# A change to a kernel

A Trainium2 kernel in Tile for eight cores. Each change is traced through the code before it is run; then its result is given, and at the end why.

## The inputs

From the reference program:

~~~python
D_MODEL = 1024
BATCH = 1
SEQ = 256
DEPTH = 2
D_MIX = D_MODEL
GLA_HEADS = 4
GLA_DV = 64
GLA_DK = GLA_DV // 2
GLA_GATE_RANK = 16
GLA_TAU = 16.0
GLA_CHUNK = 64
CONV_CH = D_MIX // 4
CONV_WIDTH = 31
SWA_Q_HEADS = 8
SWA_KV_HEADS = 2
SWA_HEAD_DIM = 64
SWA_WINDOW = 128
SWA_BLOCK = 128
D_FF = 2816
RMS_EPS = 1e-6
LN_EPS = 1e-5
kernel_name = "hybrid_gla_conformer_swa_macaron"
_drawn_inputs = setup_float32
def setup_float32(seed: int = 0) -> dict:
    key = jax.random.key(0)
    ks = jax.random.split(key, 16)
    f32 = jnp.float32
    d_in = sum(_in_proj_widths())
    nrm = lambda k, shape, scale: jax.random.normal(k, shape, f32) * scale
    return {
        "x": jax.random.normal(ks[0], (BATCH, SEQ, D_MODEL), f32),
        "norm_g": 1.0 + nrm(ks[1], (DEPTH, 6, D_MODEL), 0.05),
        "ffn_w_gate": nrm(ks[2], (DEPTH, 2, D_MODEL, D_FF), D_MODEL ** -0.5),
        "ffn_w_up": nrm(ks[3], (DEPTH, 2, D_MODEL, D_FF), D_MODEL ** -0.5),
        "ffn_w_down": nrm(ks[4], (DEPTH, 2, D_FF, D_MODEL), D_FF ** -0.5),
        "w_in": nrm(ks[5], (DEPTH, D_MODEL, d_in), D_MODEL ** -0.5),
        "gla_w_gate2": nrm(ks[6], (DEPTH, GLA_GATE_RANK, GLA_HEADS * GLA_DK), GLA_GATE_RANK ** -0.5),
        "gla_b_gate": nrm(ks[7], (DEPTH, GLA_HEADS * GLA_DK), 0.1),
        "gla_norm_g": 1.0 + nrm(ks[8], (DEPTH, GLA_HEADS, GLA_DV), 0.05),
        "conv_w": nrm(ks[9], (DEPTH, CONV_WIDTH, CONV_CH), CONV_WIDTH ** -0.5),
        "conv_b": nrm(ks[10], (DEPTH, CONV_CH), 0.02),
        "conv_ln_g": 1.0 + nrm(ks[11], (DEPTH, CONV_CH), 0.05),
        "conv_ln_b": nrm(ks[12], (DEPTH, CONV_CH), 0.02),
        "swa_sinks": nrm(ks[13], (DEPTH, SWA_Q_HEADS), 0.5),
        "w_out": nrm(ks[14], (DEPTH, D_MIX, D_MODEL), D_MIX ** -0.5),
    }
def setup_float32(seed=0):
    import zlib
    import numpy as np
    out = dict(_drawn_inputs(seed))
    spreads = {}
    factors = {'conv_ln_b': 4.034}
    for name, (base, spread) in spreads.items():
        noise = np.random.default_rng([zlib.crc32(name.encode()), seed]).standard_normal(out[name].shape)
        drawn = base * np.exp(spread * noise) if base else spread * noise
        out[name] = __import__('jax').numpy.asarray(drawn.astype(out[name].dtype))
    for name, factor in factors.items():
        out[name] = (out[name] * factor).astype(out[name].dtype)
    return out
def setup_inputs():
    return {k: jnp.asarray(v).astype(jnp.bfloat16) for k, v in setup_float32(0).items()}
~~~

## The kernel

This version passes the check below. Parts that the changes do not touch are left out, as marked.

~~~python
import numpy as np
import ml_dtypes
from concourse import mybir
import concourse.bass as bass
BF = mybir.dt.bfloat16
F32 = mybir.dt.float32
AF = mybir.ActivationFunctionType
OP = mybir.AluOpType
AX8 = ("core_a", "core_b", "hbm")
AX4 = ("core_a", "core_b")
G8 = [list(range(8))]
CH = [(0, 128), (128, 128), (256, 96)]
PREF = {}
LNS = 2.0 ** -64
LNB = 64 * float(np.log(2.0)) - 3e-4
SYNC = mybir.DependencyInfo(mybir.DependencyClass.Sync, mybir.DependencyReason.DATA)
def input_shard_spec():
    return {
        "ffn_w_gate": (None, None, None, AX8),
        "ffn_w_up": (None, None, None, AX8),
        "ffn_w_down": (None, None, AX8, None),
        "gla_w_gate2": (None, None, AX4),
        "gla_b_gate": (None, AX4),
        "gla_norm_g": (None, AX4, "hbm"),
        "conv_w": (None, None, AX8),
        "conv_b": (None, AX8),
        "conv_ln_g": (None, AX8),
        "conv_ln_b": (None, AX8),
        "swa_sinks": (None, AX8),
    }
def _tables():
    t = np.arange(128)
    mid = 16 * (t // 16) + 7
    blk = np.arange(8)
    le = lambda a, b: (a[:, None] <= b[None, :]).astype(np.float32)
    tk = le(t, 16 * blk + 7)[:, :, None] - le(t, t)[:, None, :]
    tk = tk * (t[None, None, :] < 16 * (blk + 1)[None, :, None])
    tq = le(t, t) - le(t, mid)
    tb = le(t, t)
    ts = (t[:, None] > t[None, :]).astype(np.float32)
    four = np.arange(128)[:, None]
    grp = (four == t[None, :] // 32).astype(np.float32)
    off = np.where((four < 4) & (four != t[None, :] // 32), -30000.0, 0.0)
    cst = np.concatenate([tk.reshape(128, 1024) / -16, tq / -16, tb / -16, ts / -16, le(t, t), grp, off], axis=1)
# ... lines 45 to 48 left out
    bias = np.stack([np.where(ok, (2.0 ** -(h + 1)) * dist, 1e30) for h in range(8)])
    sel = np.zeros((32, 4, 8), np.float32)
    for s in range(4):
        for g in range(8):
            sel[4 * g + s, s, g] = 1
    eye = np.zeros((128, 32), np.float32)
    eye[t, t % 32] = 1
    first = np.concatenate([np.eye(128), eye, np.pad(sel.reshape(32, 32), ((0, 96), (0, 0)))], axis=1)
# ... lines 57 to 60 left out
    def __init__(self, eng, run, outs, ins, dur):
        self.eng, self.run, self.outs, self.ins, self.dur = eng, run, outs, ins, dur
def _is_ap(x):
    return hasattr(x, "tensor") and hasattr(x, "ap")
def _box(ap):
    d = ap.ap
    ps = max(d[0][0], 1)
    p0, f0 = divmod(ap.offset, ps)
    f1 = f0 + sum((n - 1) * st for st, n in d[1:]) + 1
    if "PSUM" in str(ap.space).upper() or ".PS" in str(ap.space).upper():
        return (ap.tensor.name, 0, 128, 0, 1 << 30)
    return (ap.tensor.name, p0, p0 + d[0][1], f0, f1)
def _free(ap):
    n = 1
    for _, c in ap.ap[1:]:
        n *= c
    return n
class Rec:
    def __init__(self, key, eng):
        self.key, self.e, self.idle = key, eng, None
    def __getattr__(self, name):
        fn = getattr(self.e, name)
        key = self.key
        def call(*a, **k):
            aps = [x for x in a if _is_ap(x)] + [x for n, x in k.items() if _is_ap(x) and n != "accum_out"]
            outs, ins = [aps[0]], aps[1:]
            if "accum_out" in k:
                outs.append(k["accum_out"])
            if name == "tensor_tensor_reduce":
                outs.append(ins.pop())
            n = max(_free(x) for x in (outs[0], *ins)) if key != "PE" else _free(outs[0])
            fast = 1.0
            if key == "DVE":
                vs = [x for x in (*outs, *ins) if _free(x) > 1]
                flat = all(_box(x)[4] != 1 << 30 and x.ap[-1][0] == 1 for x in vs)
                half = all("16" in str(x.dtype) for x in vs)
                if flat and name in ("tensor_scalar", "tensor_copy"):
                    fast = 4.0 if half else 2.0
                elif flat and half and name == "tensor_tensor":
                    fast = 2.0
            wide = 0.05 if ins and _box(ins[0])[4] == 1 << 30 else 0.093
            dur = {"PE": max(0.028, n / 1950), "ACT": wide + n / 1200, "DVE": 0.065 + n / 960 / fast, "POOL": 0.3 + n * 0.0007}[key]
            if key == "ACT":
                dur += 0.093 * (("accum_out" in k) + any(_is_ap(k.get(x)) for x in ("scale", "bias")))
            if key == "PE" and "float32" in str(ins[0].dtype):
                dur *= 4
            if key == "DVE":
                dur += 0.065 * any(_is_ap(x) and _free(x) == 1 and n > 1 for x in (*a[2:], *k.values()))
            op = Op(key, lambda: fn(*a, **k), [_box(x) for x in outs], [_box(x) for x in ins], dur)
            if key == "PE":
                op.cols = n * ins[0].shape[0] / 128
                up = lambda v: 32 if v <= 32 else 64 if v <= 64 else 128
                op.mode = (up(ins[0].shape[0]), up(aps[0].shape[0]), op.ins[0][1], op.outs[0][1])
            if key == "PE" and k.get("start") and len(aps[0].shape) == 2 and aps[0].shape[1] <= 128 and self.idle is not None:
                m, w = aps[0].shape
                op.fill = w
                op.dummy = lambda: fn(aps[0], lhsT=self.idle[:, 0:m], rhs=self.idle[:, 0:w], start=True, stop=True)
            return op
        return call
def urgent(g, p):
    r = None
    while True:
        try:
            it = g.send(r)
        except StopIteration as e:
            return e.value
        if isinstance(it, list):
            it[0].bonus = p
        elif hasattr(it, "eng"):
            it.bonus = p
        r = yield it
class Send:
    bonus = 0.0
    def __init__(self, run, dst, src, kind):
        self.run, self.eng, self.kind = run, "POOL", kind
        self.outs, self.ins, self.dur = [_box(dst)], [_box(src)], 0.06
class Load:
    eng, bonus, outs, ins = "SP", 0.0, (), ()
    def __init__(self, run, gap):
        self.run, self.gap = run, gap
class Sched:
    PHASE = 8.7
    LAT = {"PE": 0.2, "ACT": 0.145, "DVE": 0.13, "POOL": 0.15, "DMA": 0.0}
    def __init__(self):
        self.loads, self.last, self.busy = [], (-1.0, None), {}
        self.free = {"SP": 0.0, "PE": 0.0, "ACT": 0.0, "DVE": 0.0, "POOL": 0.0}
        self.w, self.r, self.alias, self.label = {}, {}, {}, {}
        self.dma, self.mode, self.warm = 0.0, None, 0.0
    def _hits(self, table, box):
        for b, t, e in table.get(self.alias.get(box[0], box[0]), ()):
            if b[1] < box[2] and box[1] < b[2] and b[3] < box[4] and box[3] < b[4]:
                yield t, e
    def load(self, ap, dur, arrive=None):
        if arrive is None:
            self.free["SP"] += 0.45
            self.dma = max(self.dma, self.free["SP"] + 0.6) + dur
            arrive = self.dma + 0.9
        self.w.setdefault(_box(ap)[0], []).append((_box(ap), arrive, "DMA"))
    def ready(self, ops, eng):
        t = 0.0
        for op in ops:
            for b in op.ins:
                for end, e in self._hits(self.w, b):
                    if not (eng == "PE" and e == "PE"):
                        t = max(t, end + self.LAT[e])
                if b[4] == 1 << 30:
# ... lines 167 to 175 left out
    def note(self, op, end, eng=None):
        eng = eng or op.eng
        for table, boxes in ((self.w, op.outs), (self.r, op.ins)):
            for b in boxes:
                q = table.setdefault(self.alias.get(b[0], b[0]), [])
                q[:] = [x for x in q if x[0] != b][-40:]
                q.append((b, end, eng))
    def pref(self, op):
        if not op.outs:
            return 0.0
        nm = op.outs[0][0]
        return PREF.get(self.label.get(nm, nm), 0.0)
    def start(self, item):
        ops = item if isinstance(item, list) else [item]
        e = ops[0].eng
        return max(self.ready(ops, e), self.free[e])
    def rate(self, t):
        return 1950 if self.busy.get(int((t + self.PHASE) / 3.4133) - 1, 0) >= 3060 else 1200
    def count(self, t, cols):
        k = int((t + self.PHASE) / 3.4133)
        self.busy[k] = self.busy.get(k, 0) + cols
    def emit(self, item, t):
        ops = item if isinstance(item, list) else [item]
        if ops[0].eng == "PE" and ops[0].dummy is not None:
            w, f = ops[0].fill, max(self.free["PE"] + 0.1, self.warm)
            while True:
                d = max(0.028, w / self.rate(f))
                if f + d > t - 0.25 - 0.1 * (t - self.free["PE"]):
                    break
                ops[0].dummy()
                self.count(f, w)
                f += d
        for op in ops:
            if isinstance(op, Send):
                self.free["POOL"] = t + op.dur
                go = t + 0.45
                d = 0.73 if op.kind else 0.37
                while self.loads and self.loads[0] <= go:
                    self.dma = max(self.dma, self.loads.pop(0)) + 0.55
                go = max(go, self.dma)
# ... lines 216 to 226 left out
            else:
                d = op.dur
                if op.eng == "PE":
                    if self.rate(t) < 1900:
                        d *= 1.62
# ... lines 232 to 242 left out
    def go(self, gens):
        live = [dict(g=g, item=None, kids=None, par=None, pr=i) for i, g in enumerate(gens)]
        for x in list(live):
            self.step(x, None, live)
        while live:
            best = None
            for x in live:
                if callable(x["item"]) and x["item"]():
                    self.step(x, None, live)
                    best = 0
                    break
                if x["item"] is None or callable(x["item"]):
                    continue
                st = self.start(x["item"])
                it = x["item"]
                op = it[0] if isinstance(it, list) else it
                k = (st - op.bonus - self.pref(op), x["pr"])
                if best is None or k < best[0]:
                    best = (k, x)
            if best == 0:
                continue
            assert best is not None, "stuck"
            x = best[1]
            st = self.start(x["item"])
            self.step(x, self.emit(x["item"], st), live)
# ... lines 268 to 291 left out
def kernel(tc, ins, outs):
    nc = tc.nc
    V, A, P, T, S = nc.vector, nc.scalar, nc.gpsimd, nc.tensor, nc.sync
# ... lines 295 to 303 left out
    ):
        turn = [0]
        def ps(shape, name):
            turn[0] += 1
            return pp.tile(shape, F32, name=name, tag=f"b{turn[0] % 2}{turn[0] // 2 % 4}", bufs=1)
        def tmp(shape, dt, name, bufs=2):
            return tp.tile(shape, dt, name=name, tag=name, bufs=bufs)
        sch = Sched()
        V_, A_, P_, T_ = Rec("DVE", V), Rec("ACT", A), Rec("POOL", P), Rec("PE", T)
        def ld(o, i, dur):
            S.dma_start(out=o, in_=i)
            sch.load(o, dur)
        ng = wp.tile([96, 128], BF, name="ng")
        A.dma_start(out=ng[:], in_=ins["norm_g"].rearrange("l i (c p) -> (l i c) p", p=128))
        sch.load(ng[:], 0, 4.0)
        A.preload_act_table_set("natural_log_exp_and_others")
        pid = S.partition_id()
        xn = [tp.tile([128, 1024], BF, name=f"xn{h}", tag=("xna", "xb2")[h], bufs=1) for h in range(2)]
        ld(xn[0][:], x_d[0, 0:128, :], 0.76)
        first = wp.tile([128, 192], BF, name="first")
        ld(first[:], first_d[:, :], 0.14)
        sch.warm = sch.dma + 1.0
        ld(xn[1][:], x_d[0, 128:256, :], 0.76)
        ident, eye4, selc = first[:, 0:128], first[:, 128:160], first[0:32, 160:192]
        wg, wu, wd, wd2 = {}, {}, {}, {}
        loads = {}
        def ffn_tiles(f):
            wg[f] = wp.tile([128, 8, 352], BF, name=f"wg{f}")
            wu[f] = wp.tile([128, 8, 352], BF, name=f"wu{f}")
            wd[f] = wp.tile([128, 2, 1024], BF, name=f"wd{f}")
            wd2[f] = wp.tile([96, 1024], BF, name=f"we{f}")
        def ffn_loads(f):
            l, j = f // 2, f % 2
            gd = ins["ffn_w_gate"][l, j].rearrange("(k p) f -> p k f", p=128)
            ud = ins["ffn_w_up"][l, j].rearrange("(k p) f -> p k f", p=128)
            dd = ins["ffn_w_down"][l, j]
            r = []
            for k in range(0, 8, 2):
                r.append((wg[f][:, k:k + 2, :], gd[:, k:k + 2, :]))
                r.append((wu[f][:, k:k + 2, :], ud[:, k:k + 2, :]))
            for c in range(2):
                r.append((wd[f][:, c, :], dd[128 * c:128 * c + 128, :]))
            r.append((wd2[f][:], dd[256:352, :]))
            return r
# ... lines 348 to 354 left out
        xo = wp.tile([32, 1024], BF, name="xo")
# ... lines 356 to 358 left out
        for l in range(2):
            wa.append(wp.tile([128, 8, 112], BF, name=f"wa{l}"))
            wm.append(wp.tile([128, 8, 128], BF, name=f"wm{l}"))
            wr.append(wp.tile([128, 8, 2, 4, 32], BF, name=f"wr{l}"))
            wn.append(wp.tile([128, 8, 160], BF, name=f"wn{l}"))
            wo.append(wp.tile([128, 1024], BF, name=f"wo{l}"))
        def mix_loads(l):
            wi = ins["w_in"][l].rearrange("(k p) f -> p k f", p=128)
            h, q = pid // 2, pid // 4
            seg = lambda off, n: wi[:, :, bass.ds(off, n)]
            r = [
                (wr[l][:, :, 0, 0, :], seg(h * 32 + 128, 32)),
                (wr[l][:, :, 1, 0, :], seg(h * 32, 32)),
                (wa[l][:, :, 96:112], wi[:, :, 768:784]),
                (wa[l][:, :, 64:96], seg(pid * 32 + 512, 32)),
                (wa[l][:, :, 32:64], seg(pid * 32 + 1040, 32)),
                (wa[l][:, :, 0:32], seg(pid * 32 + 784, 32)),
                (wm[l][:, :, 0:64], seg(pid * 64 + 1296, 64)),
                (wm[l][:, :, 64:128], seg(q * 64 + 1808, 64)),
                (wn[l][:, :, 0:64], seg(q * 64 + 1936, 64)),
                (wn[l][:, :, 64:96], seg(pid * 32 + 256, 32)),
                (wn[l][:, :, 96:128], seg(h * 128 + 288 - pid * 32, 32)),
            ]
            wod = ins["w_out"][l]
            r.append((wo[l][0:32, :], wod[bass.ds(pid * 32, 32), :]))
            r.append((wo[l][32:64, :], wod[bass.ds(pid * 32 + 256, 32), :]))
            r.append((wo[l][64:128, :], wod[bass.ds(pid * 64 + 512, 64), :]))
            return r
        def mix_fix(l, P=P):
            r = []
            for j in range(2):
                r.append(P.tensor_copy(wr[l][:, :, j, 1:4, :], wr[l][:, :, j, 0:1, :].broadcast_to([128, 8, 3, 32])))
            r.append(P.tensor_copy(wn[l][:, :, 128:160], wr[l][:, :, 0, 0, :]))
            return r
        cst = wp.tile([128, 1792], BF, name="cst")
        tk, tqb, tsuf, cmask = cst[:, 0:1024], cst[:, 1024:1280], cst[:, 1280:1408], cst[:, 1408:1536]
        grp, off = cst[:, 1536:1664], cst[:, 1664:1792]
        swb = wp.tile([128, 256], BF, name="swb")
        cw = wp.tile([32, 2, 32], BF, name="cw")
        V.memset(cw[:], 0.0)
        P.dma_start(out=cw[0:31, :, :], in_=ins["conv_w"].rearrange("l w c -> w l c"))
        pvb = wp.tile([64, 8], BF, name="pvb")
        P.dma_start(out=pvb[0:32, 0:2], in_=ins["gla_norm_g"].rearrange("l a p -> p (l a)"))
        P.dma_start(out=pvb[32:64, 2:4], in_=ins["conv_b"].rearrange("l p -> p l"))
        P.dma_start(out=pvb[32:64, 4:6], in_=ins["conv_ln_g"].rearrange("l p -> p l"))
        P.dma_start(out=pvb[32:64, 6:8], in_=ins["conv_ln_b"].rearrange("l p -> p l"))
        snb = wp.tile([128, 2], BF, name="snb")
        P.dma_start(out=snb[:], in_=ins["swa_sinks"].rearrange("l a -> (l a)").partition_broadcast(128))
        g2 = wp.tile([128, 2, 32], BF, name="g2")
        P.dma_start(out=g2[32:48, :, :], in_=ins["gla_w_gate2"].rearrange("l k f -> k l f"))
        P.dma_start(out=g2[48:49, :, :], in_=ins["gla_b_gate"].rearrange("l f -> (l f)").rearrange("(a l f) -> a l f", a=1, l=2))
        ld(swb[:], bias_d[bass.ds(pid, 1)].rearrange("a p f -> (a p) f"), 0.2)
        ld(cst[:], cst_d[:, :], 1.4)
        ones = wp.tile([128, 128], BF, name="ones")
        V.memset(ones[:], 1.0 / 1024)
        one1 = wp.tile([128, 32], BF, name="one1")
        V.memset(one1[:], 1.0)
        o64 = wp.tile([64, 32], BF, name="o64")
        V.memset(o64[:], 1.0 / 64)
        onf = wp.tile([128, 32], F32, name="onf")
        V.memset(onf[:], 1.0 / 4096)
        gl = []
        for h in range(2):
            gl.append(wp.tile([128, 128], BF, name=f"gl{h}"))
            P.memset(gl[h][32:64, :], 1.0)
        U = []
        for l in range(2):
            U.append(wp.tile([128, 288], BF, name=f"U{l}"))
            P.memset(U[l][:], 0.0)
        gn = wp.tile([128, 12, 8], F32, name="gn")
        xr = [wp.tile([128, 8, 16], F32, name=f"xr{h}") for h in range(2)]
        h0 = [wp.tile([128, 8, 128], BF, name=f"h0{h}") for h in range(2)]
        pv = wp.tile([64, 8], F32, name="pv")
        sn = wp.tile([128, 2], F32, name="sn")
        nb = wp.tile([64, 2], F32, name="nb")
        V.memset(nb[0:32, :], 0.0)
        fft = [[wp.tile([128, 257], F32, name=f"ff{l}{h}") for h in range(2)] for l in range(2)]
        wkt = [wp.tile([64, 256], BF, name=f"kt{l}") for l in range(2)]
        dg = [wp.tile([128, 8, 32], BF, name=f"dg{l}") for l in range(2)]
        hT = {}
        def bc(g, n):
            return g.unsqueeze(2).broadcast_to([128, 8, n])
        r1 = [wp.tile([128, 8, 128], BF, name=f"ra{i}") for i in range(12)]
        r2 = [wp.tile([128, 8, 128], BF, name=f"rb{i}") for i in range(10)]
        rs = [wp.tile([128, 256], F32, name=f"rs{i}") for i in range(4)]
        fin = [wp.tile([128, 1024], BF, name=f"fin{i}") for i in range(2)]
        queue = []
        queue += mix_loads(0) + ffn_loads(1) + mix_loads(1) + ffn_loads(2) + ffn_loads(3)
        nfix = {14: 0, 39: 1}
        sent = [0]
        with tc.collective(
            replica_groups=G8,
            shared_outs=[t[:] for t in r1 + r2 + rs + fin],
            sems=28,
        ) as cc:
            sem = iter(cc.sems)
            def loader():
                def run(last):
                    if sent[0] >= 39 and done[0] < 2 or sent[0] >= 50 and done[1] < 2:
                        return None
                    o, i = queue.pop(0)
                    d = S.dma_start(out=o, in_=i)
                    tc.add_manual_dep(d.ins, last[1].ins.name, SYNC, reason="paced")
                    sent[0] += 1
                    return o
                while queue:
                    k = sent[0]
                    yield Load(run, 0.6 if k < 14 else 1.4)
                    if sent[0] > k and sent[0] in nfix:
                        for op in mix_fix(nfix[sent[0]], P_):
                            yield op
                        fixed.append(1)
            def exch(dst, src, big=True, **kw):
                def run():
                    s = next(sem)
                    inc = cc.remote_dma_broadcast_einops(dst, src, remote_sem=s, **kw)
                    cc.wait_inc(s, inc, acquire=[dst])
                return Send(run, dst, src, big)
            def half(h):
                fl = set()
                need = lambda k: (lambda: k in fl)
                def tmp(shape, dt, name, bufs=1):
                    t = tp.tile(shape, dt, name=name, tag=f"{name}{h}", bufs=bufs)
                    sch.alias[_box(t[:])[0]] = sch.label[_box(t[:])[0]] = f"{name}{h}"
                    return t
                def ps(i, shape, name):
                    t = pp.tile(shape, F32, name=name, tag=f"b{h}{i}", bufs=1)
                    sch.alias[_box(t[:])[0]] = f"b{h}{i}"
                    sch.label[_box(t[:])[0]] = f"{name}{h}"
                    return t
                def sigm(t, shape, name, rows=slice(None)):
                    e = tmp(shape, F32, name)
                    yield A_.activation(e[rows], t, AF.Exp, scale=-1.0)
                    yield A_.activation(e[rows], e[rows], AF.Ln, scale=LNS, bias=LNS)
                    yield A_.activation(e[rows], e[rows], AF.Exp, scale=-1.0, bias=-LNB)
                    return e
                def rsqrt(out, in_, name):
                    n, p0 = in_.shape[-1], in_.shape[0]
                    t = tmp([128, n], F32, name)
                    yield A_.activation(t[0:p0], in_, AF.Ln, bias=1e-6)
                    yield A_.activation(out, t[0:p0], AF.Exp, scale=-0.5)
                def banks():
                    return [ps(i, [128, n, 128], "d" + "abc"[i]) for i, n in ((0, 3), (1, 3), (2, 2))]
                def push(D, dst):
                    snd = tmp([128, 8, 8, 16], BF, "snd")
                    for i, d in enumerate(D):
                        o = snd[:, :, 3 * i:min(3 * i + 3, 8), :].rearrange("p s c t -> p c s t")
                        v = d[:].rearrange("p c (s t) -> p c s t", t=16)
                        op = V_.tensor_copy(o, v) if i == 1 else A_.activation(o, v, AF.Copy)
                        op.outs = [(f"part{h}{i}", 0, 128, 0, 1)]
                        yield op
                    e = exch(dst[:], snd[:].rearrange("p s c t -> p s (c t)"), rearrange="R P S F -> S P R F")
                    e.ins = [(f"part{h}{i}", 0, 128, 0, 1) for i in range(3)]
                    yield e
                def ffn(f, dst):
# ... lines 514 to 517 left out
                    G = {}
                    def pe():
                        for nm, w, bs in (("g", wg[f], (0, 1)), ("u", wu[f], (2, 3))):
                            for i, cs in enumerate(((0, 1), (2,))):
                                p_ = G[nm, i] = ps(bs[i], [128, 2, 128], nm)
                                for c in cs:
                                    o, m = CH[c]
                                    yield [T_.matmul(p_[0:m, c - cs[0], :], lhsT=w[:, k, o:o + m], rhs=rhs(k), start=k == 0, stop=k == 7) for k in range(8)]
                                fl.add((nm, i))
                    def sil(i, cs):
                        n, m = len(cs), slice(0, CH[cs[-1]][1])
                        yield need(("g", i))
                        t = tmp([128, n, 128], F32, f"ft{i}")
                        s_ = yield from sigm(G["g", i][m, 0:n], [128, n, 128], f"ff{i}", m)
                        yield V_.tensor_tensor(t[m], s_[m], G["g", i][m, 0:n], OP.mult)
                        yield need(("u", i))
                        yield V_.tensor_tensor(act[m, cs[0]:cs[-1] + 1, :], t[m], G["u", i][m, 0:n], OP.mult)
                        fl.add(("a", i))
                    def down():
                        yield need(("a", 0))
                        D = banks()
                        mm = lambda c, j: T_.matmul(
                            D[c // 3][:, c % 3, :],
                            lhsT=wd[f][:, j, 128 * c:128 * c + 128] if j < 2 else wd2[f][:, 128 * c:128 * c + 128],
                            rhs=act[0:CH[j][1], j, :], start=j == 0, stop=j == 2)
                        cs = [range(3 * i, min(3 * i + 3, 8)) for i in range(3)]
                        yield need(("a", 1))
                        for r in cs:
                            yield [mm(c, j) for c in r for j in range(3)]
                        G["d"] = D
# ... lines 548 to 550 left out
                def post(src, gi, last, dst):
                    x = xr[h]
                    if h == 0 and gi % 6 == 3:
                        yield lambda: gi // 6 in st_
                    Sa, Sb = ps(2, [128, 8, 16], "S_"), ps(3, [128, 2, 16], "ss")
                    S_, ss, s2 = Sa[:], Sb[:, 0, :], Sb[:, 1, :]
                    yield [T_.matmul(S_.rearrange("p c t -> p (c t)"), lhsT=ident, rhs=src[:, r, :], start=r == 0, stop=r == 7) for r in range(8)]
                    sq = tmp([128, 8, 16], BF, "sq")
                    yield A_.activation(sq[:], S_, AF.Square)
                    gs = tmp([128, 8, 16], F32, "gs")
                    yield V_.tensor_tensor(gs[:], S_, bc(gn[:, gi, :], 16), OP.mult)
                    yield [T_.matmul(ss, lhsT=ones[:], rhs=sq[:, c, :], start=c == 0, stop=c == 7) for c in range(8)]
                    rr = tmp([128, 16], F32, "rr")
                    yield from rsqrt(rr[:], ss, "lr")
                    t = tmp([128, 8, 16], F32, "pt_")
                    yield V_.tensor_tensor(t[:], gs[:], rr[:].unsqueeze(1).broadcast_to([128, 8, 16]), OP.mult)
                    if last:
                        xb = tmp([128, 8, 16], BF, "xb")
                        yield V_.tensor_tensor(xb[:], x[:], t[:], OP.add)
                        da, db = ps(0, [128, 4, 128], "da"), ps(1, [128, 4, 128], "db")
                        fo = tmp([16, 1024], BF, "fo")
                        for i, d in enumerate((da, db)):
                            yield [T_.matmul(d[0:16, c, :], lhsT=xb[:, 4 * i + c, :], rhs=ident, start=True, stop=True) for c in range(4)]
                        yield A_.activation(fo[:, 0:512], da[0:16].rearrange("p c t -> p (c t)"), AF.Copy)
                        yield V_.tensor_copy(fo[:, 512:1024], db[0:16].rearrange("p c t -> p (c t)"))
                        yield exch(fin[h][:], fo[:], repeat="R p f -> S (R p) f")
                        S.dma_start(out=out_d[0, 128 * h:128 * h + 128, :], in_=fin[h][:])
                        return
                    yield V_.tensor_tensor(x[:], x[:], t[:], OP.add)
                    sq2 = tmp([128, 8, 16], BF, "sq2")
                    yield A_.activation(sq2[:], x[:], AF.Square)
                    gx = tmp([128, 8, 16], F32, "gx")
                    yield P_.tensor_tensor(gx[:], x[:], bc(gn[:, gi + 1, :], 16), OP.mult)
                    yield [T_.matmul(s2, lhsT=ones[:], rhs=sq2[:, c, :], start=c == 0, stop=c == 7) for c in range(8)]
                    r2_ = tmp([128, 16], F32, "r2_")
                    yield from rsqrt(r2_[:], s2, "l2")
                    hs = tmp([128, 8, 16], BF, "hs")
                    e = yield V_.tensor_tensor(hs[:], gx[:], r2_[:].unsqueeze(1).broadcast_to([128, 8, 16]), OP.mult)
                    yield exch(dst[:], hs[:].rearrange("p c t -> p (c t)"), repeat="R P F -> S P R F")
                    v = dst[:].rearrange("p r (c t) -> p r c t", t=16)
                    hT[h] = lambda k: v[:, :, k, :]
                    hT[h, "r"] = v
                def mixer(l, dst, rst):
                    fl.clear()
                    yield lambda: len(fixed) > l
                    rhs, src = hT[h], hT[h, "r"]
                    lo, t0 = 256 - 128 * (h + 1), 128 * h
                    c32 = slice(32, 64)
                    oc = tmp([128, 128], BF, "oc")
                    zc, zz = tmp([64, 128], F32, "zc"), tmp([64, 128], F32, "zz")
                    G = {}
                    def proj(p_, w):
                        return [T_.matmul(p_, lhsT=w(k), rhs=rhs(k), start=k == 0, stop=k == 7) for k in range(8)]
                    rp = lambda j: (lambda k: wr[l][:, k, j].rearrange("p a b -> p (a b)"))
                    def pe():
                        pga = ps(2, [128, 128], "pga")
                        G["pa"], G["pg"], G["pr"], G["pl"] = pga[0:32], pga[32:64], pga[64:96], pga[96:112]
                        yield proj(pga[0:112, :], lambda k: wa[l][:, k, :])
                        fl.add("pg")
# ... lines 610 to 620 left out
                    def hcopy():
                        hc = G["hc"] = tmp([128, 8, 8, 16], BF, "hc")
                        yield P_.tensor_copy(hc[:], src.rearrange("p r c t -> p c r t"))
                        fl.add("hc")
                    def gate():
# ... lines 626 to 631 left out
                        az = tmp([128, 32], F32, "az")
                        yield A_.activation(az[:], z, AF.Exp, scale=-1.0)
                        yield A_.activation(az[:], az[:], AF.Ln, scale=LNS, bias=LNS)
                        gb = tmp([128, 4, 32], BF, "gb")
                        G["gb"] = gb
# ... lines 637 to 641 left out
                        ek = tmp([128, 512], F32, "ek")
                        yield A_.activation(ek[:], dk[:], AF.Exp)
                        yield need("pk")
                        kk = tmp([128, 2, 128], BF, "kk")
                        yield V_.tensor_tensor(kk[:], ek[:, 0:256].rearrange("p (a t) -> p a t", a=2), G["pk"].unsqueeze(1).broadcast_to([128, 2, 128]), OP.mult)
                        qq = tmp([128, 2, 128], BF, "qq")
                        yield V_.scalar_tensor_tensor(qq[:], ek[:, 256:512].rearrange("p (a t) -> p a t", a=2), 32 ** -0.5,
                                                      G["pq"].unsqueeze(1).broadcast_to([128, 2, 128]), OP.mult, OP.mult)
                        ato = ps(1, [128, 384], "at")
                        at, og, om = ato[:, 0:128], ato[0:64, 128:256], ato[0:32, 256:384]
                        ev = lambda v, a: v.rearrange("p (i a t) -> p i a t", a=2, t=16)[:, :, a, :]
                        yield [T_.matmul(ev(at, a), lhsT=kk[:, a, :], rhs=ev(qq[:, 0, :], a), start=True, stop=True) for a in range(2)]
                        atb = tmp([128, 128], BF, "atb")
                        yield V_.tensor_tensor(atb[:], at, cmask, OP.mult)
                        yield need("nt")
                        nt = nat[h, l]
# ... lines 658 to 661 left out
                        osq = tmp([64, 128], BF, "osq")
                        yield A_.activation(osq[:], og, AF.Square)
                        yield T_.matmul(om, lhsT=o64[:], rhs=osq[:], start=True, stop=True)
                        orr = tmp([32, 128], F32, "orr")
                        ou = tmp([32, 128], F32, "ou")
                        yield V_.scalar_tensor_tensor(ou[:], og[0:32, :], pv[0:32, l:l + 1], zc[0:32], OP.mult, OP.mult)
                        yield from rsqrt(orr[:], om, "lo")
                        yield P_.tensor_tensor(zz[0:32, :], ou[:], orr[:], OP.mult)
                        fl.add("oc0")
                    def state():
                        yield need("ow")
                        yield need("oc0")
                        gb, nt = G["gb"], nat[h, l]
                        sus = ps(3, [128, 96], "su")
                        su, sp_ = sus[:, 0:32], sus[0:32, 32:96]
                        yield T_.matmul(su, lhsT=tsuf, rhs=gb[:, 0, :], start=True, stop=True)
                        es = tmp([128, 32], F32, "es")
                        yield A_.activation(es[:], su, AF.Exp)
                        kh = tmp([128, 32], BF, "kh")
                        yield V_.tensor_tensor(kh[:], es[:], nt[:, 128:160], OP.mult)
                        yield T_.matmul(sp_, lhsT=kh[:], rhs=nt[:, 64:128], start=True, stop=True)
                        stt = tmp([32, 64], BF, "stt")
                        yield V_.tensor_copy(stt[:], sp_)
                        st_[l] = stt
                    def conv():
                        yield need("pg")
                        tg = yield from sigm(G["pg"], [32, 128], "cg")
                        for s in range(3):
                            q = slice(32 * s, 32 * s + 32)
                            yield V_.tensor_tensor(U[l][q, t0 + 30 - s:t0 + 158 - s], tg[:], G["pa"], OP.mult)
                            if s == 0:
                                yield A_.activation(U[l][96:128, t0 + 27:t0 + 155], U[l][0:32, t0 + 30:t0 + 158], AF.Copy)
                        ucol[h, l] = 1
                        if h == 1:
                            yield lambda: (0, l) in ucol
                        yield lambda: setup and "zc" in fl
                        ysp = ps(2, [128, 384], "y")
                        y, sp = ysp[:, 0:128], ysp[0:16, 128:384]
                        yield [T_.matmul(y[32:64, :], lhsT=dg[l][:, g, :], rhs=U[l][:, t0 + 4 * g:t0 + 4 * g + 128], start=g == 0, stop=g == 7) for g in range(8)]
                        yy = tmp([64, 2, 128], BF, "yy")
                        yf = tmp([64, 128], F32, "yf")
                        yield V_.tensor_scalar(yf[c32], y[c32, :], pv[c32, 2 + l:3 + l], None, OP.add)
                        yield A_.activation(yy[c32, 1, :], yf[c32], AF.Square)
                        yield V_.tensor_copy(yy[c32, 0, :], yf[c32])
                        yield T_.matmul(sp, lhsT=one1[c32, 0:16], rhs=yy[c32].rearrange("p a t -> p (a t)"), start=True, stop=True)
                        sts = tmp([16, 256], F32, "sts")
                        e = yield V_.tensor_copy(sts[:], sp)
                        yield exch(rst[:], sts[:], big=False, repeat="R p f -> S (R p) f")
                        lm = ps(2, [128, 256], "lm")
                        yield T_.matmul(lm[32:64, :], lhsT=onf[:], rhs=rst[:], start=True, stop=True)
                        mq = tmp([64, 128], F32, "mq")
                        yield A_.activation(mq[c32], lm[c32, 0:128], AF.Square)
                        vr = tmp([64, 128], F32, "vr")
                        yield V_.tensor_tensor(vr[c32], lm[c32, 128:256], mq[c32], OP.subtract)
                        yield V_.tensor_scalar(vr[c32], vr[c32], 0.0, None, OP.max)
                        yield A_.activation(vr[c32], vr[c32], AF.Ln, bias=1e-5)
                        dl = tmp([64, 128], F32, "dl")
                        yield V_.tensor_tensor(dl[c32], yf[c32], lm[c32, 0:128], OP.subtract)
                        rl = tmp([64, 128], F32, "rl")
                        yield A_.activation(rl[c32], vr[c32], AF.Exp, scale=-0.5)
                        yield V_.scalar_tensor_tensor(zc[c32], dl[c32], pv[c32, 4 + l:5 + l], rl[c32], OP.mult, OP.mult)
                        yield P_.tensor_scalar(zz[c32], zc[c32], pv[c32, 6 + l:7 + l], None, OP.add)
                        yield need("oc0")
                        e = tmp([64, 128], F32, "ce")
                        yield A_.activation(e[:], zc[:], AF.Exp, scale=-1.0, bias=nb[:, l:l + 1])
                        yield A_.activation(e[:], e[:], AF.Ln, scale=LNS, bias=LNS)
                        yield A_.activation(e[:], e[:], AF.Exp, scale=-1.0, bias=-LNB)
                        yield V_.tensor_tensor(oc[0:64, :], zz[:], e[:], OP.mult)
                    def swa():
                        yield need("pn")
                        qT = tmp([64, 128], BF, "qT")
                        yield A_.activation(qT[:], G["p1"][0:64, :], AF.Copy, scale=-0.125)
                        yield V_.tensor_copy(wkt[l][:, t0:t0 + 128], G["p1"][64:128, :])
                        nt = tmp([128, 160], BF, "nt")
                        yield A_.activation(nt[:], G["pn"], AF.Copy)
                        nat[h, l] = nt
                        fl.add("nt")
# ... lines 739 to 741 left out
                        sc, pt = scp[:, 0:256], scp[:, 256:512].rearrange("p (a b) -> p a b", a=2)
                        yield T_.matmul(sc[:, lo:256], lhsT=qT[:], rhs=wkt[l][:, 0:t0 + 128], start=True, stop=True)
                        mx = tmp([128, 1], F32, "mx")
                        ff = fft[l][h]
# ... lines 746 to 748 left out
                        den = tmp([128, 1], F32, "den")
                        yield A_.activation(pe_[:, lo:257], ff[:, lo:257], AF.Exp, scale=-1.0, bias=mx[:, 0:1], accum_out=den[:])
                        ri = tmp([128, 1], F32, "ri")
                        yield V_.reciprocal(ri[:], den[:])
                        dr = tmp([128, 128], BF, "dr")
                        yield V_.tensor_scalar(dr[:], ident, ri[:, 0:1], None, OP.mult)
                        ptb = tmp([128, 2, 128], BF, "ptb")
                        bs = range(1 - h, 2)
                        yield [T_.matmul(pt[:, b, :], lhsT=pe_[:, 128 * b:128 * b + 128], rhs=dr[:], start=True, stop=True) for b in bs]
                        yield A_.activation(ptb[:, 1 - h:2, :], pt[:, 1 - h:2, :], AF.Copy)
                        ow = ps(3, [128, 128], "ow")
                        yield [T_.matmul(ow[64:128, :], lhsT=nat[b * h if h else 0, l][:, 0:64], rhs=ptb[:, b, :], start=b == 1 - h, stop=b == 1) for b in bs]
                        yield A_.activation(oc[64:128, :], ow[64:128, :], AF.Copy)
                        fl.add("ow")
                    if h == 0:
                        yield {state()}
                    yield (urgent(conv(), 0.3), urgent(gate(), 0.15), urgent(swa(), 0.1), hcopy(), pe())
                    D = banks()
# ... lines 767 to 769 left out
                def gain():
                    gps = ps(3, [128, 96], "gps")
                    yield T_.matmul(gps[:], lhsT=ng[:], rhs=ident[0:96, 0:96], start=True, stop=True)
                    yield V_.tensor_copy(gn[:].rearrange("p a c -> p (a c)"), gps[:])
                    setup_g.append(1)
                def first_norm():
                    if h == 1:
                        yield lambda: early
                    junk = tmp([128, 1024], BF, "snd")
                    ssx = tmp([128, 2], F32, "ssx")
                    yield A_.activation(junk[:, 0:512], xn[h][:, 0:512], AF.Square, scale=1.0 / 32, accum_out=ssx[:, 0:1])
                    yield V_.tensor_tensor_reduce(junk[:, 512:1024], xn[h][:, 512:1024], xn[h][:, 512:1024], 1.0 / 1024, 0.0, OP.mult, OP.add, ssx[:, 1:2])
                    if h == 0:
                        yield {gain()}
                    yield V_.tensor_tensor(ssx[:, 0:1], ssx[:, 0:1], ssx[:, 1:2], OP.add)
                    rx = tmp([128, 1], F32, "rx")
                    yield from rsqrt(rx[:], ssx[:, 0:1], "lx")
                    xs = tmp([128, 1024], BF, "hc")
                    yield V_.tensor_scalar(xs[:], xn[h][:], rx[:, 0:1], None, OP.mult)
                    early.append(1)
                    D = banks()
                    for d, o, n in ((D[1], 3, 3), (D[0], 0, 3), (D[2], 6, 2)):
                        yield [T_.matmul(d[:, c, :], lhsT=xs[:, 128 * (o + c):128 * (o + c) + 128], rhs=ident, start=True, stop=True) for c in range(n)]
                    yield lambda: setup_g
                    for c in range(3, 6):
                        yield A_.activation(h0[h][:, c, :], D[1][:, c - 3, :], AF.Copy, scale=gn[:, 0, c:c + 1])
                    for d, o, n in ((D[0], 0, 3), (D[2], 6, 2)):
                        yield V_.tensor_tensor(h0[h][:, o:o + n, :], d[:], gn[:, 0, o:o + n].unsqueeze(2).broadcast_to([128, n, 128]), OP.mult)
                    hT[h] = lambda k: h0[h][:, k, :]
                def own_x():
                    xps = ps(3, [128, 8, 16], "xps")
                    yield [T_.matmul(xps[:, c, :], lhsT=xo[:, 128 * c:128 * c + 128], rhs=ident[0:32, 16 * h:16 * h + 16], start=True, stop=True) for c in range(8)]
                    yield V_.tensor_copy(xr[h][:], xps[:])
                    if h == 0:
                        for i in (1, 5, 7, 11):
                            yield V_.tensor_scalar(gn[:, i, :], gn[:, i, :], 0.5, None, OP.mult)
                def params():
                    yield V_.tensor_copy(pv[0:32, 0:2], pvb[0:32, 0:2])
                    yield V_.tensor_copy(pv[32:64, 2:8], pvb[32:64, 2:8])
                    yield V_.tensor_scalar(sn[:], snb[:], -1.0, None, OP.mult)
                    yield V_.tensor_scalar(nb[32:64, 0:2], pvb[32:64, 6:8], -1.0, None, OP.mult)
                    for l in range(2):
                        for i in range(2):
                            yield V_.tensor_copy(fft[l][i][:, 256:257], sn[:, l:l + 1])
                        wv = ps(1, [128, 8], "wv")
                        yield [T_.matmul(wv[32 * s:32 * s + 32, :], lhsT=cw[:, l, :], rhs=selc[:, 8 * s:8 * s + 8], start=True, stop=True) for s in range(4)]
                        yield V_.tensor_tensor(dg[l][:], eye4.unsqueeze(1).broadcast_to([128, 8, 32]), wv[:].unsqueeze(2).broadcast_to([128, 8, 32]), OP.mult)
                    setup.append(1)
                yield from urgent(first_norm(), 0.3)
                for s in range(6):
                    l, j = s // 3, s % 3
                    b1 = r1[2 * s + h]
                    if j == 1:
                        yield from mixer(l, b1, rs[2 * l + h])
                    else:
                        yield from ffn(2 * l + j // 2, b1)
                    if s == 0 and h == 0:
                        yield {params()}
                    if s == 0:
                        yield from own_x()
                        if h == 1:
                            yield lambda: len(gains) > 0
                        else:
                            gains.append(1)
                    X = urgent(post(b1, 6 * l + 2 * j + 1, s == 5, r2[2 * s + h] if s < 5 else None), 0.4)
                    yield from X
            nat, st_, ucol, done, fixed, setup = {}, {}, {}, [0] * 4, [], []
            setup_g, gains, early = [], [], []
            E = mybir.EngineType
            with tc.manual_schedule(engines={E.PE, E.Activation, E.DVE, E.Pool}):
                sch.go([half(0), half(1), loader()])
~~~

## The check

Each version is built for the chip and then run in the instruction-level simulator with its race detector on. The run must end, and the outputs must be finite and agree with the reference within bounds. A version can fail by a data race, a semaphore race, a deadlock, NaN or inf, wrong values, a read of memory that it has not written, or a refusal by the build. The simulator fills memory that was never written with NaN and refuses most reads of bytes that still belong to an earlier tile. Tile gives a tile its slot at its first write; tiles of one tag take their slots in the order in which the code first writes them, while other ready work may be reordered; a deadlock over slots is found when the kernel is built. The race detector takes semaphore waits and drains, with what follows from them, as order. Queue order serves between TensorE's matmuls and transposes, except in the row-tile case below; on another engine it does not order a compute instruction's write after an earlier compute instruction's read, whatever the distance. It also counts as data races, when nothing orders them, two engines on one PSUM bank and 32-partition quadrant, reads included; two matmuls from different row tiles of one tiling mode into one bank and quadrant; and two Pool instructions in which different Q7 cores both read or both write the same 16 partitions, the cores being counted from each operand's start partition. A wait on an engine's compute instruction covers its earlier compute instructions. Most reads of SBUF or PSUM bytes last written under another tensor's name are refused, padding included.

## Change 1, to the kernel above

~~~diff
--- before.py
+++ after.py
@@ -4,6 +4,7 @@
 import concourse.bass as bass
 BF = mybir.dt.bfloat16
 F32 = mybir.dt.float32
+F32R = mybir.dt.float32r
 AF = mybir.ActivationFunctionType
 OP = mybir.AluOpType
 AX8 = ("core_a", "core_b", "hbm")
@@ -102,7 +103,7 @@
             dur = {"PE": max(0.028, n / 1950), "ACT": wide + n / 1200, "DVE": 0.065 + n / 960 / fast, "POOL": 0.3 + n * 0.0007}[key]
             if key == "ACT":
                 dur += 0.093 * (("accum_out" in k) + any(_is_ap(k.get(x)) for x in ("scale", "bias")))
-            if key == "PE" and "float32" in str(ins[0].dtype):
+            if key == "PE" and str(ins[0].dtype).endswith("float32"):
                 dur *= 4
             if key == "DVE":
                 dur += 0.065 * any(_is_ap(x) and _free(x) == 1 and n > 1 for x in (*a[2:], *k.values()))
@@ -415,8 +416,10 @@
         V.memset(one1[:], 1.0)
         o64 = wp.tile([64, 32], BF, name="o64")
         V.memset(o64[:], 1.0 / 64)
-        onf = wp.tile([128, 32], F32, name="onf")
-        V.memset(onf[:], 1.0 / 4096)
+        onf = wp.tile([128, 32], F32R, name="onf")
+        onf_ = wp.tile([128, 32], F32, name="onf_")
+        V.memset(onf_[:], 1.0 / 4096)
+        V.tensor_copy(onf[:], onf_[:])
         gl = []
         for h in range(2):
             gl.append(wp.tile([128, 128], BF, name=f"gl{h}"))
@@ -440,7 +443,7 @@
             return g.unsqueeze(2).broadcast_to([128, 8, n])
         r1 = [wp.tile([128, 8, 128], BF, name=f"ra{i}") for i in range(12)]
         r2 = [wp.tile([128, 8, 128], BF, name=f"rb{i}") for i in range(10)]
-        rs = [wp.tile([128, 256], F32, name=f"rs{i}") for i in range(4)]
+        rs = [wp.tile([128, 256], F32R, name=f"rs{i}") for i in range(4)]
         fin = [wp.tile([128, 1024], BF, name=f"fin{i}") for i in range(2)]
         queue = []
         queue += mix_loads(0) + ffn_loads(1) + mix_loads(1) + ffn_loads(2) + ffn_loads(3)
@@ -479,12 +482,13 @@
                 need = lambda k: (lambda: k in fl)
                 def tmp(shape, dt, name, bufs=1):
                     t = tp.tile(shape, dt, name=name, tag=f"{name}{h}", bufs=bufs)
-                    sch.alias[_box(t[:])[0]] = sch.label[_box(t[:])[0]] = f"{name}{h}"
+                    sch.alias[_box(t[:])[0]] = f"{name}{h}"
+                    sch.label[_box(t[:])[0]] = f"{name}{h}.{cur[h]}"
                     return t
                 def ps(i, shape, name):
                     t = pp.tile(shape, F32, name=name, tag=f"b{h}{i}", bufs=1)
                     sch.alias[_box(t[:])[0]] = f"b{h}{i}"
-                    sch.label[_box(t[:])[0]] = f"{name}{h}"
+                    sch.label[_box(t[:])[0]] = f"{name}{h}.{cur[h]}"
                     return t
                 def sigm(t, shape, name, rows=slice(None)):
                     e = tmp(shape, F32, name)
@@ -686,11 +690,11 @@
                     def conv():
                         yield need("pg")
                         tg = yield from sigm(G["pg"], [32, 128], "cg")
-                        for s in range(3):
-                            q = slice(32 * s, 32 * s + 32)
-                            yield V_.tensor_tensor(U[l][q, t0 + 30 - s:t0 + 158 - s], tg[:], G["pa"], OP.mult)
-                            if s == 0:
-                                yield A_.activation(U[l][96:128, t0 + 27:t0 + 155], U[l][0:32, t0 + 30:t0 + 158], AF.Copy)
+                        u0 = U[l][0:32, t0 + 30:t0 + 158]
+                        yield V_.tensor_tensor(u0, tg[:], G["pa"], OP.mult)
+                        yield A_.activation(U[l][96:128, t0 + 27:t0 + 155], u0, AF.Copy)
+                        for s in (1, 2):
+                            yield V_.tensor_copy(U[l][32 * s:32 * s + 32, t0 + 30 - s:t0 + 158 - s], u0)
                         ucol[h, l] = 1
                         if h == 1:
                             yield lambda: (0, l) in ucol
@@ -704,7 +708,7 @@
                         yield A_.activation(yy[c32, 1, :], yf[c32], AF.Square)
                         yield V_.tensor_copy(yy[c32, 0, :], yf[c32])
                         yield T_.matmul(sp, lhsT=one1[c32, 0:16], rhs=yy[c32].rearrange("p a t -> p (a t)"), start=True, stop=True)
-                        sts = tmp([16, 256], F32, "sts")
+                        sts = tmp([16, 256], F32R, "sts")
                         e = yield V_.tensor_copy(sts[:], sp)
                         yield exch(rst[:], sts[:], big=False, repeat="R p f -> S (R p) f")
                         lm = ps(2, [128, 256], "lm")
@@ -817,6 +821,7 @@
                     setup.append(1)
                 yield from urgent(first_norm(), 0.3)
                 for s in range(6):
+                    cur[h] = s
                     l, j = s // 3, s % 3
                     b1 = r1[2 * s + h]
                     if j == 1:
@@ -834,7 +839,7 @@
                     X = urgent(post(b1, 6 * l + 2 * j + 1, s == 5, r2[2 * s + h] if s < 5 else None), 0.4)
                     yield from X
             nat, st_, ucol, done, fixed, setup = {}, {}, {}, [0] * 4, [], []
-            setup_g, gains, early = [], [], []
+            setup_g, gains, early, cur = [], [], [], [0, 0]
             E = mybir.EngineType
             with tc.manual_schedule(engines={E.PE, E.Activation, E.DVE, E.Pool}):
                 sch.go([half(0), half(1), loader()])
~~~

### Trace

1. Hunks in order.
 - `F32R` is a new dtype name.
 - The PE cost test becomes `endswith("float32")`, which touches only durations.
 - `onf` becomes a float32r tile [128, 32], with a new F32 tile `onf_`, a memset and a `tensor_copy`.
 - The four `rs` tiles become float32r. They are in `shared_outs`.
 - `sch.label` gets a suffix `.{cur[h]}`.
 - `conv` computes the gated product once into `U[l][0:32]`, and rows 32:64 and 64:96 become copies of it.
 - `sts` becomes float32r.
 - `cur[h] = s` is set in the loop, and `cur` is created as `[0, 0]`.

2. Cost test. A float32r operand no longer has its duration multiplied by 4. `op.dur` feeds only the order in which `go` picks items. Dependencies come from the tile accesses, which Tile tracks, so a changed order still gets its waits. `_tables` and parts of `emit` and `ready` are left out, but none of them is altered by the diff. A different pick order is the only effect.

3. `cur`: is it bound before its first use? `half` contains `yield`, so its body runs only inside `sch.go([...])`. The line `setup_g, gains, early, cur = [], [], [], [0, 0]` stands before that. `first_norm` calls `tmp` with `cur[h] == 0`, then `s` goes 0, 1, up to 5. `cur[h] = s` is a subscript store, so no local name is created.

4. Labels. `pref` does `PREF.get(self.label.get(nm, nm), 0.0)`, and `PREF = {}`, so every lookup gives 0.0 before and after. `alias`, which the hazard lookup `_hits` uses, keeps `f"{name}{h}"` and `f"b{h}{i}"`. The printed uses show no functional effect.

5. `U`, first trip h = 0, l = 0, t0 = 0. `u0` is rows 0:32, columns 30 to 157. ACT copies it to rows 96:128, columns 27 to 154. DVE copies it to rows 32:64 at 29 to 156 (s = 1) and to rows 64:96 at 28 to 155 (s = 2). The old code wrote `tg * pa` at the same columns, `30 - s` to `158 - s`. Both round the fp32 product to bf16 once, and a bf16 copy adds nothing, so the values are identical.

6. `U`, h = 1, t0 = 128. `u0` is 158 to 285, and the copies land at 157 to 284, 156 to 283 and, through ACT, 155 to 282. The tile has 288 columns, so nothing runs out of bounds. The half 0 matmuls read `t0 + 4 * g` to +127, so up to 155, and the ACT write at 155 meets them as before. Tile orders those by its tracking of the tile.

7. Is the new read-after-write on VectorE safe? The first `tensor_tensor` writes `u0` and the next DVE instruction may read it at once. The Trainium skill's VectorE page warns that DRAIN does not make a same-engine read-after-write safe without a semaphore. Here both operands are Tile tiles, and Tile emits the semaphore for each tracked RAW edge. The manual schedule fixes order, while the waits still come from Tile. The reads of `u0` by ACT and by DVE overlap only as reads in SBUF, which is no conflict. Each copy has one input, so two inputs in different quadrants cannot arise. Starts at odd columns such as 29 are multiples of 2 bytes, which bf16 permits.

8. The bank of `pga`. `G["pa"]` was read three times by DVE and is now read once. PSUM use shrinks. `G["pg"]` is still read in `sigm`. No wait was attached to the removed reads apart from their slot release.

9. `onf`. `V.memset(onf_[:], 1.0 / 4096)` writes all 128 x 32, and `V.tensor_copy(onf[:], onf_[:])` writes all of `onf` under its own name. 1/4096 is a power of two, so rounding to float32r keeps it exact. The growth is 128 bytes per partition.

10. `sts` and `rs` as data. `sts` [16, 256] is wholly written by `tensor_copy` from `sp`. `rst` [128, 256] receives eight blocks of 16 rows, `S (R p) f`, so all 128 partitions are filled. 16 equal rows for each of 8 cores, times 1/4096, make 16 / 4096 = 1/256 of the sum over 256 channels, which is the mean. The count is unchanged. Reduced mantissa in the sums would perturb a mean and a second moment slightly, and the later `OP.max` with 0 and the `1e-5` bias keep `Ln` finite.

11. The exchange with float32r at both ends. Is it a plain copy? The Trainium skill's DMA page says that a float32r source is read as float32, so a float32r destination always casts, and that a cast is allowed on SWDGE only. `Send` has `eng = "POOL"`, so a cast might be accepted if the remote DMA goes out from GpSimd. The call `cc.remote_dma_broadcast_einops(dst, src, ...)` does not print its queue or its dtype rule. This is a possible refusal, not a certain one.

12. The matmul itself: `T_.matmul(lm[32:64, :], lhsT=onf[:], rhs=rst[:], start=True, stop=True)`. K = 128, M = 32, N = 256, and the output is 1 KiB in one bank. Both operands are float32r, so the dtypes match. The output begins at PSUM partition 32. Is that column position legal for float32r? The TensorE page of the Trainium skill makes the output's start partition the column tile, so M = 32 at partition 32 is column tile 32, a column mask of one strip. Its PSUM page says float32r matmuls force `col_grp=0xf`, all four strips. A full 128-column position has to start at partition 0, while the output demands position 32.

13. Does anything on the lines resolve that clash? The F32 version was an ordinary fp32 matmul, which needs no forced column group, so the old placement says nothing about the new dtype. The lines keep `lm[32:64, :]` with `onf` of only 32 columns. No zero columns pad the stationary operand so that an output starting at 0 could cover rows 32 to 63. The Trainium skill does not quote the builder's message for this case, but an operand placement that contradicts the forced column group is one that a build check would reject. The instruction is reached in every `conv`, in both halves and both layers, on any schedule.

14. Neighbours of that matmul. `lm` has the same bank tag `b{h}2` as `ysp`, and readers `mq`, `vr` and `dl` stay on partitions 32:64, so no new PSUM race shows. Only the dtype of this matmul is at issue.

15. Weighing. The `U` rewrite, the labels, `cur` and the cost test close. The float32r chain carries the risk: first the column placement at partition 32 against the forced full column group, met when the kernel is built, and second the float32r destination of the remote DMA, also a build matter. Both come before any simulated value. The forecast is that the build refuses the kernel at the `lm[32:64, :]` matmul. What remains open is whether the builder checks that placement at all. If it does not, the values would come out right.

Verdict before the run: the build refuses it (chance of passing: 30 in 100).

### Result

The version passed the check.

## Why change 1 passed

A near version was refused by the build:

~~~text
AssertionError: memset: ap has dtype dt.float32r, which MEMSET cannot write (the compiler back end fails NEFF generation with NCC_IXCG864, an ISA check); memset a float32 bitcast of the access pattern instead, ap.bitcast(dt.float32), which fills it with the constant's float32 bits (a float32r matmul truncates the low 12 mantissa bits of whatever the tile holds)
~~~

From that version to this one:

~~~diff
--- before.py
+++ after.py
@@ -418,5 +418,7 @@
         V.memset(o64[:], 1.0 / 64)
         onf = wp.tile([128, 32], F32R, name="onf")
-        V.memset(onf[:], 1.0 / 4096)
+        onf_ = wp.tile([128, 32], F32, name="onf_")
+        V.memset(onf_[:], 1.0 / 4096)
+        V.tensor_copy(onf[:], onf_[:])
         gl = []
         for h in range(2):
~~~

The place most likely to break was how `onf` gets its bytes once its dtype is `F32R`. The near version wrote it with `V.memset(onf[:], 1.0 / 4096)`. The build refused that: the message says MEMSET cannot write `dt.float32r`, an ISA check. The rule comes from the message.

In this version `V.memset(onf_[:], 1.0 / 4096)` fills an F32 tile, and `V.tensor_copy(onf[:], onf_[:])` moves all 128 x 32 elements into `onf` under its own name. The near version differs from this one only in those lines, so they are what removes the refusal. The value 1/4096 is a power of two, so the loss of low mantissa bits that the message names leaves it exact.

The other operand, `rst`, is `F32R` too, and so is its source `sts`, written by `V_.tensor_copy(sts[:], sp)`. Both ends of `exch` therefore share one dtype. The message says a float32r matmul truncates the low 12 mantissa bits; the statistics lose precision, and the check's bounds held.

In `conv`, the copies read `u0`, a bf16 value the old code rounded from the same product, so the rows of `U` match. Tile tracks the new read-after-write and adds the wait.

The trace in hindsight. Steps 12 and 13 went wrong. Step 12 took the PSUM page's remark about float32r and `col_grp=0xf`, which tells how far `first_mm` clears has-written bits, as a ban on an output at partition 32. That page goes on to say that silicon cleared only the written quadrants, and gives no such placement rule. Step 13 then claimed a build check "would reject" it, with no page supporting that. `lm[32:64, :]` has 32 rows at column tile 32, and `onf[:]` has 32 columns: the TensorE page's match between output start and column tile holds.

Step 11 left a refusal open. The skill's sentence says a float32r source read as float32 makes a float32r destination a cast, and that GpSimd may cast. `Send` has `eng = "POOL"`, though the queue of the remote DMA is not printed; the build accepted the exchange.

Step 2 said too much in making a different pick order the only effect: where `self.idle` is set, `emit` calls `ops[0].dummy()` for as long as the modelled times leave a gap, so changed durations can also change how many filler matmuls are issued. They do no harm, since the `start=True` matmul that follows overwrites the same output.

Step 9 listed the memset and copy but never asked why an F32 tile was needed; that was the risky spot. The second fault named does not occur in the passing version. The float32r matmul at column tile 32 was run in the simulator only, so its behaviour on a chip is not shown here.

To carry over. When a constant tile becomes float32r, check which instruction fills it, since MEMSET cannot write that dtype; and do not turn a remark about which has-written bits are cleared into a rule on where a matmul's output may start.
